# A change to a kernel

A Trainium2 kernel in Tile. Each change is traced through the code before it is run; then its result is given, and at the end why.

## The inputs

From the reference program:

~~~python
D_MODEL = 1024
BATCH = 1
SEQ = 2048
DEPTH = 1
D_MIX = D_MODEL
DN_WIDTH = D_MIX // 2
DN_HEADS = 4
DN_HEAD_DIM = DN_WIDTH // DN_HEADS
CONV_K = 4
DN_CHUNK = 64
SGU_WIDTH = D_MIX - DN_WIDTH
SGU_GROUPS = 4
SGU_GROUP_DIM = SGU_WIDTH // SGU_GROUPS
SGU_CHUNK = 128
IN_COLS = 4 * DN_WIDTH + 2 * DN_HEADS + 2 * SGU_WIDTH
MOE_GROUPS = 8
EXPERTS_PER_GROUP = 8
N_EXPERTS = MOE_GROUPS * EXPERTS_PER_GROUP
TOP_K = 2
D_EXPERT = D_MODEL // 2
MOE_BLOCK = 128
DEEPNORM_ALPHA = (2.0 * DEPTH) ** 0.25
DEEPNORM_BETA = (8.0 * DEPTH) ** -0.25
LN_EPS = 1e-5
RMS_EPS = 1e-6
kernel_name = "hybrid_deltanet_sgu_hmoe_deepnorm"
_first_inputs = setup_inputs
_narrow_inputs = setup_inputs
~~~

The reference program's inputs, by name, type and shape:

~~~text
x: float32 [1, 2048, 1024]
w_in: float32 [1, 1024, 3080]
conv_w: float32 [1, 4, 1536]
a_log: float32 [1, 4]
dt_bias: float32 [1, 4]
dn_norm_w: float32 [1, 128]
sgu_ln_g: float32 [1, 512]
sgu_ln_b: float32 [1, 512]
w_spatial: float32 [1, 4, 128, 128]
b_spatial: float32 [1, 4, 128]
w_out: float32 [1, 1024, 1024]
ln1_g: float32 [1, 1024]
ln1_b: float32 [1, 1024]
w_router_group: float32 [1, 1024, 8]
b_router_group: float32 [1, 8]
w_router_expert: float32 [1, 1024, 64]
b_router_expert: float32 [1, 64]
w_gate: float32 [1, 64, 1024, 512]
w_up: float32 [1, 64, 1024, 512]
w_down: float32 [1, 64, 512, 1024]
ln2_g: float32 [1, 1024]
ln2_b: float32 [1, 1024]
~~~

## The kernel

This version passes the check below. Parts that the changes do not touch are left out, as marked.

~~~python
import math
from contextlib import ExitStack
import numpy as np
import concourse.bass as bass
import concourse.tile as tile
from concourse import mybir
from concourse.masks import make_identity
F32 = mybir.dt.float32
FR = mybir.dt.float32r
BF = mybir.dt.bfloat16
I32 = mybir.dt.int32
U32 = mybir.dt.uint32
AF = mybir.ActivationFunctionType
OP = mybir.AluOpType
AX = mybir.AxisListType
PSUM = bass.MemoryType.PSUM
P = 128
D = 1024
S = 2048
NT = S // P
CH = 512
NCH = S // CH
TPC = CH // P
H = 4
KD = D // P
NE = 64
DE = 512
# ... lines 28 to 34 stand in the diff
    return ap.to_broadcast(shape)
def chain(*gens):
    for g in gens:
        yield from g
class Threads:
    def __init__(self):
        self.t = 0.0
        self.side = []
    def add(self, gen, prio, delay=0):
        s = [prio, self.t + delay, gen, True]
        self.side.append(s)
        self.side.sort(key=lambda x: x[0])
# ... lines 47 to 78 left out
class K:
    def __init__(self, tc, ins, out, scr):
        self.tc, self.nc, self.i, self.out, self.scr = tc, tc.nc, ins, out, scr
    def split(self, hi, lo, src):
        nc = self.nc
        nc.scalar.activation(hi, src, AF.Copy)
        nc.vector.tensor_tensor(lo, src, hi.bitcast(F32), OP.subtract)
    def mm3(self, out, xh, xl, wh, wl, start, stop):
        nc = self.nc
        nc.tensor.matmul(out, xh, wh, start=start, stop=False)
        nc.tensor.matmul(out, xh, wl, start=False, stop=False)
        nc.tensor.matmul(out, xl, wh, start=False, stop=stop)
    def consts(self, pool):
        nc = self.nc
        self.ident = pool.tile([P, P], F32, name="ident")
# ... lines 94 to 96 left out
    def rpow(self, out, in_, w):
        self.nc.gpsimd.tensor_tensor(out, in_, self.half[:, :w], OP.pow)
    def mixer(self, base, keep, moe_load):
        tc, nc, I = self.tc, self.nc, self.i
        ident = self.ident
        hb = [P, H, P]
        CB = 16
# ... lines 104 to 109 left out
        def pool(ctx, name, bufs, side, space=None):
            kw = {"space": space} if space is not None else {}
            return ctx.enter_context(tc.tile_pool(name=name, bufs=bufs, side=side, reuse_waits="tile", **kw))
        fp = pool(right, "m_f", 4, "right")
        tp = pool(right, "m_t", 2, "right")
        sp = pool(right, "m_s", 2, "right")
        psall = ExitStack()
        psb = pool(psall, "m_pb", 4, "left", PSUM)
        psd = pool(psall, "m_pd", 4, "left", PSUM)
        cp = pool(left, "m_c", 1, "left")
# ... lines 120 to 128 left out
        def rows(v):
            return bc(v.unsqueeze(2), hb)
# ... lines 131 to 136 left out
            def load(f):
                while f.next_load < len(f.src) and f.next_load < f.next_split + f.depth:
                    ap, n, width, dst = f.src[f.next_load]
                    r = f.wp.tile([P, f.width], F32, tag="raw", bufs=f.depth, name="wr")
                    rv = r[:, :n * width].rearrange("p (k n) -> p k n", k=n)
                    nc.sync.dma_start(rv, ap)
                    f.raw.append(rv)
                    f.next_load += 1
            def split(f):
                ap, n, width, dst = f.src[f.next_split]
                if dst is None:
                    hi = f.wp.tile([P, f.width], FR, tag="hi", bufs=f.parts, name="whi")[:, :n * width].rearrange("p (k n) -> p k n", k=n)
                    lo = f.wp.tile([P, f.width], FR, tag="lo", bufs=f.parts, name="wlo")[:, :n * width].rearrange("p (k n) -> p k n", k=n)
                else:
                    hi, lo = dst()
                f.load()
                self.split(hi, lo, f.raw.pop(0))
                f.out.append((hi, lo))
                f.next_split += 1
                f.load()
            def get(f):
                f.next_get += 1
                while f.next_split < min(f.limit, f.next_get + f.ahead):
                    f.split()
                return f.out.pop(0)
        GV = [(0, 4), (4, 4)]
        def xtile():
            return (xp.tile([P, 2, CH], FR, tag="xh", name="xh"), xp.tile([P, 2, CH], FR, tag="xl", name="xl"))
# ... lines 165 to 179 left out
        nc.gpsimd.affine_select(tri, ones, pattern=[[1, P]], compare_op=OP.is_ge, fill=0.0,
                                base=0, channel_multiplier=-1)
        gts = cp.tile([P, P], F32, name="gts")
        nc.gpsimd.affine_select(gts, ones, pattern=[[-1, P]], compare_op=OP.is_gt, fill=0.0,
                                base=0, channel_multiplier=1)
# ... lines 185 to 191 left out
        nc.sync.dma_start(sgg, I["sgu_g"])
        sgb = cp.tile([P, H], F32, name="sgb")
        nc.sync.dma_start(sgb, I["sgu_b"])
        dnw = cp.tile([P, 1], F32, name="dnw")
        nc.sync.dma_start(dnw, I["dn_w"])
        wsT = cp.tile(hb, F32, name="wsT")
# ... lines 198 to 204 stand in the diff
        id16 = cp.tile([P, CB, CB], F32, name="id16")
        hpos = cp.tile([P, 16], F32, name="hpos")
        carry = cp.tile([P, 12, 3], F32, name="carry")
        St = [sp.tile(hb, F32, name=f"S{z}", bufs=1) for z in range(2)]
# ... lines 209 to 215 stand in the diff
            nc.vector.memset(hpos, 0.5)
            for b in (16, 32, 64):
                t = cp.tile([P, P], F32, name=f"blk{b}")
                tv = t.rearrange("p (a c) -> p a c", c=b)
                nc.gpsimd.affine_select(tv, ones.rearrange("p (a c) -> p a c", c=b),
                                        pattern=[[-b, P // b], [0, b]], compare_op=OP.is_ge,
# ... lines 222 to 230 left out
            nc.gpsimd.affine_select(id16, bc(ones[:, 0:1].unsqueeze(2), [P, CB, CB]), pattern=[[1, CB], [-1, CB]],
                                    compare_op=OP.is_equal, fill=0.0, base=0, channel_multiplier=0)
            nc.scalar.activation(alog, alog, AF.Exp)
        def setup_cst():
            pr = psd.tile([P, 512], F32, tag="dn", name="prs")
            nc.tensor.matmul(pr, ones, wsT.rearrange("p g t -> p (g t)"), start=True, stop=True)
            for g in range(H):
# ... lines 238 to 247 stand in the diff
        def four(lhsT, rhs, name):
            p = psd.tile(hb, F32, tag="dn", name=name)
            for h in range(H):
                nc.tensor.matmul(p[:, h, :], lhsT(h), rhs(h), start=True, stop=True)
            return p
        def tfour(src, name):
            p = psd.tile(hb, F32, tag="dn", name=name)
# ... lines 255 to 269 left out
        def tokmajor(o, width, fin):
            ps = [psb.tile([P, 512], F32, tag="big", name="pz") for _ in range(TPC)]
            for k in range(KD):
                xpiece(o, k // 2)
                if k % 4 == 0:
                    hi, lo = o.feed.get()
# ... lines 276 to 282 left out
        def chmajor(o, fin, last=False):
# ... lines 284 to 287 left out
            ps = psb.tile([P, 512], F32, tag="big", name="pm")
# ... lines 289 to 379 left out
                mv = sp.tile([P, H, 2], F32, tag="mv", bufs=4, name="mv")
                for g in range(H):
                    st = sp.tile([P, 6], F32, tag="st", name="st")
                    nc.vector.bn_stats(st, o.vg[t][:, g * P:(g + 1) * P])
                    nc.vector.bn_aggr(mv[:, g, :], st)
                rs = sp.tile([P, H], F32, tag="rs", bufs=4, name="rs")
# ... lines 386 to 424 left out
            pg = psd.tile([P, 512], F32, tag="dn", name="pg")
# ... lines 426 to 438 left out
                pd = psd.tile([P, 512], F32, tag="dn", name="pd")
# ... lines 440 to 453 left out
            rk = o.rk = sp.tile(sh, F32, tag="rk", name="rk", bufs=1)
# ... lines 455 to 496 left out
            pr = sp.tile([P, CB, CB], F32, tag="pr", name="pr", bufs=1)
# ... lines 498 to 559 left out
                    T = fp.tile(hb, F32, tag="T", name="T")
# ... lines 561 to 589 left out
        def scan(o):
# ... lines 591 to 601 left out
            for t in range(TPC):
# ... lines 603 to 605 left out
                R = tp.tile(hb, F32, tag="R", bufs=1, name="R")
# ... lines 607 to 630 left out
        run = Threads()
# ... lines 632 to 645 left out
        cp2 = pool(base, "o_c", 1, "left")
        yp = pool(base, "o_y", 4, "left")
        wp2 = pool(base, "o_w", 2, "left")
        bp2 = pool(base, "o_b", 2, "left")
        sp2 = pool(base, "o_s", 1, "left")
        g1 = cp2.tile([P, D], F32, name="g1")
        nc.sync.dma_start(g1, I["ln1_g"].partition_broadcast(P))
        b1 = cp2.tile([P, D], F32, name="b1")
        nc.sync.dma_start(b1, I["ln1_b"].partition_broadcast(P))
        wr = cp2.tile([P, KD, 72], F32, name="wr")
        nc.sync.dma_start(wr, I["w_r"])
        br = cp2.tile([P, 72], F32, name="br")
# ... lines 658 to 667 stand in the diff
        nc.gpsimd.affine_select(lts, onesb, pattern=[[1, P]], compare_op=OP.is_gt, fill=0.0,
                                base=0, channel_multiplier=-1)
        eacc = cp2.tile([P, NE], BF, name="eacc")
        nc.vector.memset(eacc, 0.0)
        scat = []
        def ytile(kp, n):
            return lambda: (yp.tile([P, 2, CH], FR, tag="yh", name="yh").rearrange("p a (b n) -> p (a b) n", n=n),
                            yp.tile([P, 2, CH], FR, tag="yl", name="yl").rearrange("p a (b n) -> p (a b) n", n=n))
        units = [(c, 0, TPC) for c in range(NCH - 1)] + [(NCH - 1, t, 2) for t in range(0, TPC, 2)]
        pcs = []
        for c, t0, nt in units:
# ... lines 679 to 690 left out
        def main_c(o, side):
            c, t0, nt = o.unit
            kp, halves = 1024 // (nt * P), 1 if nt == TPC else 2
            o.xr, o.ln, o.done, yy = [], 0, 0, []
            o.st = sp2.tile([P, TPC, 2, 6], F32, tag="st", name="st2")
            def residual(t):
                rows_of.append((o, t))
                if len(rows_of) > NXR:
                    v, z = rows_of[-1 - NXR]
                    run.until(lambda: v.done > z)
                tt = c * TPC + t0 + t
                o.xr.append(bp2.tile([P, D], F32, tag="xr", bufs=NXR, name="xr"))
                nc.sync.dma_start(o.xr[t], I["x"][tt * P:(tt + 1) * P, :])
            for z in range(0, 2, halves):
                ps = [[psb.tile([P, 512], F32, tag="big", name="po2") for _ in range(halves)] for _ in range(nt)]
# ... lines 706 to 734 left out
        def norm(o):
            c, t0, nt = o.unit
            mv = sp2.tile([P, TPC, 2], F32, tag="mv", name="mv2")
            rs = sp2.tile([P, 2, TPC], F32, tag="rs", name="rs2")
            for t in range(nt):
                for z in range(2):
                    if z == 1 or nt < TPC:
                        nc.vector.bn_stats(o.st[:, t, z, :], o.xr[t][:, z * 512:(z + 1) * 512])
                nc.vector.bn_aggr(mv[:, t, :], o.st[:, t])
            nc.vector.tensor_scalar(rs[:, 0, :nt], mv[:, :nt, 1], LN_EPS, None, op0=OP.add)
            self.rpow(rs[:, 0, :nt], rs[:, 0, :nt], nt)
            yield 0, 1000
            nc.vector.scalar_tensor_tensor(rs[:, 1, :nt], mv[:, :nt, 0], -1.0, rs[:, 0, :nt], OP.mult, OP.mult)
            for t in range(nt + 1):
                if t < nt:
                    nc.scalar.activation(o.xr[t], o.xr[t], AF.Identity, bias=rs[:, 1, t:t + 1], scale=rs[:, 0, t:t + 1])
                if t > 0:
                    xr = o.xr[t - 1]
                    nc.vector.tensor_tensor(xr, xr, g1, OP.mult)
                    (nc.gpsimd if t % 2 else nc.vector).tensor_tensor(xr, xr, b1, OP.add)
                    o.ln = t
                yield 0, 700
        def logits(o):
            c, t0, nt = o.unit
            t0 += c * TPC
            o.pl = psd.tile([P, TPC, 72], F32, tag="dn", name="pl")
            for t, xr in enumerate(o.xr):
# ... lines 762 to 764 left out
                for z in range(2):
                    pt = tfour(lambda k: xr[:, (4 * z + k) * P:(4 * z + k + 1) * P], "pt")
                    nc.scalar.activation(hT[:, 4 * z:4 * z + 4, :], pt, AF.Copy)
                yield 880, 2500
                nc.sync.dma_start(self.scr["h"][(t0 + t) * P:(t0 + t + 1) * P, :], xr)
                o.done = t + 1
                for k in range(KD):
                    nc.tensor.matmul(o.pl[:, t, :], hT[:, k, :], wr[:, k, :], start=k == 0, stop=k == KD - 1)
                yield 1000, 0
        def route(o):
# ... lines 775 to 781 stand in the diff
            o = O()
            o.unit, o.before = unit, before
            if u == 2:
                run.finish(prev.sc)
                run.finish(*prev.outs)
                right.close()
                moe_load()
                keep["ring"] = {i: [] for i in range(2)}
                loads = [lambda i=i, k=k: keep["ring"][i].append(self.load1(i, k)) for i in range(2) for k in range(12)]
            run.main(main_c(o, run.add))
            before = o
# ... lines 793 to 804 stand in the diff
            return sp.tile([P, TPC, n], dt, tag=tag, name=tag)[:, :T]
        gm, gi = s3(8, "gm"), s3(8, "gi", U32)
        for t in range(T):
            nc.vector.max(gm[:, t, :], lg[:, t, 0:8])
            nc.vector.max_index(gi[:, t, :], gm[:, t, :], lg[:, t, 0:8])
        yield 0, 500
# ... lines 811 to 831 left out
        ee = s3(2, "ee")
# ... lines 833 to 844 left out
        pp = psd.tile([P, T, NE], F32, tag="dn", name="pp2")
        for t in range(T):
            nc.tensor.matmul(pp[:, t, :], lts, EB[:, t, :], start=True, stop=False)
            for v in range(t):
                nc.tensor.matmul(pp[:, t, :], onesb, EB[:, v, :], start=False, stop=False)
            nc.tensor.matmul(pp[:, t, :], onesb, eacc, start=False, stop=True)
        for t in range(T):
            nc.vector.tensor_tensor(eacc, eacc, EB[:, t, :], OP.add)
        pg = s3(1, "pg")
# ... lines 854 to 868 stand in the diff
        nc.vector.tensor_reduce(po[:, :, 0:1], E1, AX.X, OP.add)
        nc.vector.tensor_tensor(E2, E2, pp, OP.mult)
        nc.vector.tensor_reduce(po[:, :, 1:2], E2, AX.X, OP.add)
        yield 0, 500
# ... lines 873 to 895 stand in the diff
                scat.append(ins)
# ... lines 897 to 991 stand in the diff
            wrow = cp.tile([P, 12], F32, name="wrow")
            nc.gpsimd.iota(wrow, pattern=[[1, 12]], base=0, channel_multiplier=12, allow_small_or_imprecise_dtypes=True)
            nc.vector.tensor_tensor(bl, bl, el, OP.add)
            nc.vector.tensor_scalar(li, el, float(NE), float(S * NE), op0=OP.is_ge, op1=OP.mult)
# ... lines 996 to 1024 stand in the diff
                    i, k = todo.pop(0)
                    seg[i].ws.append(load1(i, k))
                    held[0] += 1
            def split():
                if queue:
                    i, k = queue.pop(0)
# ... lines 1031 to 1041 stand in the diff
                g.xh = tp.tile([P, KD, P], FR, tag="xh", name="exh")
                g.xl = tp.tile([P, KD, P], FR, tag="xl", name="exl")
                for z in range(2):
                    pt = ps_t.tile([P, 4, P], F32, tag="tr", name="ept")
                    for k in range(4):
# ... lines 1047 to 1055 stand in the diff
                    g.pu = ps_g.tile([P, DE], F32, tag="gu", name="pu3")
                hi_, lo_ = g.parts[k]
                self.mm3(g.pg, g.xh[:, k, :], g.xl[:, k, :], hi_[:, :DE], lo_[:, :DE], k == 0, k == KD - 1)
                self.mm3(g.pu, g.xh[:, k, :], g.xl[:, k, :], hi_[:, DE:], lo_[:, DE:], k == 0, k == KD - 1)
            def hidden(g):
                g.sg = tp.tile([P, DE], F32, tag="sg", name="sg")
                nc.scalar.activation(g.sg, g.pg, AF.Silu)
                nc.vector.tensor_tensor(g.sg, g.sg, g.pu, OP.mult)
            def hidden_t(g):
                if g is None:
                    return
                pt = ps_t.tile([P, 4, P], F32, tag="tr", name="hpt")
                for k in range(4):
# ... lines 1069 to 1082 stand in the diff
                if g is None:
# ... lines 1084 to 1182 stand in the diff
                    self.mixer(base, keep, lambda: self.ring(ring))
# ... lines 1184 to 1197 stand in the diff
    x = a["x"][0]
    o["x"] = x
    o["xT"] = x.T.reshape(KD, P, NCH, CH).transpose(2, 1, 0, 3)
    w = a["w_in"][0]
    order = np.r_[512:1024, 1024:1536, 0:512, 1536:2048, 2056:2568]
    o["w_q"] = w[:, order].reshape(KD, P, 20, P).transpose(2, 1, 0, 3)
    order = np.r_[2048:2056, 2568:3080]
    o["w_v"] = w[:, order].reshape(KD, P, 2, 260).transpose(2, 1, 0, 3)
    order = np.r_[512:1024, 1024:1536, 0:512]
# ... lines 1207 to 1217 left out
    dn = a["w_down"][0].reshape(NE, DE // P, P, D)
    o["w_e"] = np.concatenate([gu, dn], 1).transpose(0, 2, 1, 3)
    return {k: np.ascontiguousarray(v) for k, v in o.items()}
_IN_ORDER = ["x", "xT", "w_q", "w_v", "conv_w", "w_sp", "b_sp", "sgu_g", "sgu_b", "dn_w", "a_log", "dt_b", "w_out",
             "ln1_g", "ln1_b", "ln2_g", "ln2_b", "w_r", "b_r", "w_e"]
def kernel(**inputs):
    import concourse.bacc as _bacc
    from concourse.bass_utils import run_bass_kernel_spmd as _run
# ... lines 1226 to 1237 stand in the diff
~~~

## The check

Each version is built for the chip and then run in the instruction-level simulator with its race detector on. The run must end, and the outputs must be finite and agree with the reference within bounds. A version can fail by a data race, a semaphore race, a deadlock, NaN or inf, wrong values, a read of memory that it has not written, or a refusal by the build. The simulator fills memory that was never written with NaN and refuses most reads of bytes that still belong to an earlier tile. Tile gives a tile its slot at its first write; tiles of one tag take their slots in the order in which the code first writes them, while other ready work may be reordered; a deadlock over slots is found when the kernel is built.

## Change 1, to the kernel above

~~~diff
--- before.py
+++ after.py
@@ -28,7 +28,10 @@
 ALPHA = 2.0 ** 0.25
 LN_EPS = 1e-5
 RMS_EPS = 1e-6
-ORDER = [g * 8 + j for j in range(8) for g in range(8)]
+NF = 4
+NBIG = 5
+RUN = (NE - NF - NBIG) // NBIG
+BLOCKS = NF + NBIG * (RUN + 2)
 NR = 24
 SENT = 4096
 def bc(ap, shape):
@@ -198,7 +201,6 @@
         nc.sync.dma_start(wsT, I["w_sp"])
         cst = cp.tile(hb, F32, name="cst")
         nc.sync.dma_start(cst.rearrange("p g t -> p (g t)"), I["b_sp"].partition_broadcast(P))
-        zero = cp.tile([P, 512], F32, name="zero")
         fill = cp.tile([P, 512], I32, name="fill")
         blk = {P: ones}
         bm = {}
@@ -209,7 +211,6 @@
         def setup():
             nc.gpsimd.affine_select(wsT, wsT, pattern=[[0, H], [1, P]], compare_op=OP.is_ge, fill=0.0,
                                     base=0, channel_multiplier=-1)
-            nc.gpsimd.memset(zero, 0.0)
             nc.gpsimd.memset(fill, SENT)
             nc.vector.memset(carry, 0.0)
             nc.vector.memset(St[0], 0.0)
@@ -238,10 +239,6 @@
                 nc.vector.scalar_tensor_tensor(cst[:, g, :], pr[:, g * P:(g + 1) * P], sgb[:, g:g + 1], cst[:, g, :],
                                                OP.mult, OP.add)
         prefills = []
-        zb = bc(zero.unsqueeze(1), [P, 4, 512])
-        pv = self.out[:S, :].rearrange("(p r) c -> p (r c)", p=P)
-        for z in range(8):
-            prefills.append((pv[:, z * 2048:(z + 1) * 2048], zb))
         tv = self.scr["tab"].rearrange("(p r) c -> p (r c)", p=P)
         for z in range(2):
             prefills.append((tv[:, z * 2048:(z + 1) * 2048], bc(fill.unsqueeze(1), [P, 4, 512])))
@@ -658,10 +655,11 @@
         nc.sync.dma_start(br, I["b_r"].partition_broadcast(P))
         io64 = cp2.tile([P, NE], F32, name="io64")
         nc.gpsimd.iota(io64, pattern=[[1, NE]], base=0, channel_multiplier=0, allow_small_or_imprecise_dtypes=True)
-        tok = cp2.tile([P, NT], I32, name="tok")
-        nc.gpsimd.iota(tok, pattern=[[P, NT]], base=0, channel_multiplier=1)
-        tokm = cp2.tile([P, NT], F32, name="tokm")
-        nc.gpsimd.iota(tokm, pattern=[[P, NT]], base=-SENT, channel_multiplier=1, allow_small_or_imprecise_dtypes=True)
+        rec = cp2.tile([P, NT, 2, 4], I32, name="rec")
+        nc.gpsimd.iota(rec[:, :, :, 0], pattern=[[P, NT], [0, 2]], base=0, channel_multiplier=1)
+        nc.gpsimd.iota(rec[:, :, :, 2], pattern=[[2 * P, NT], [1, 2]], base=0, channel_multiplier=2)
+        for j in range(2):
+            nc.vector.memset(rec[:, :, j, 3].bitcast(F32), ALPHA if j == 0 else 0.0)
         onesb = cp2.tile([P, P], BF, name="onesb")
         nc.vector.memset(onesb, 1.0)
         lts = cp2.tile([P, P], BF, name="lts")
@@ -775,7 +773,7 @@
             c, t0, nt = o.unit
             lg = sp2.tile([P, TPC, 72], F32, tag="lg", name="lg")[:, :nt]
             nc.vector.tensor_tensor(lg, o.pl[:, :nt], bc(br.unsqueeze(1), [P, nt, 72]), OP.add)
-            yield from self.route(c * TPC + t0, lg, sp2, psd, io64, tok, tokm, onesb, lts, eacc, scat)
+            yield from self.route(c * TPC + t0, lg, sp2, psd, io64, rec, onesb, lts, eacc, scat)
         prev.sc = run.add(chain(attn(prev), scan(prev)), 0)
         before = None
         for u, unit in enumerate(units):
@@ -793,12 +791,72 @@
         while loads:
             loads.pop(0)()
         run.finish()
+        self.plan(keep, sp2, cp2, psd, io64, onesb, lts, eacc)
+        psall.close()
+    def plan(self, keep, sp, cp, psd, io64, onesb, lts, eacc):
+        nc = self.nc
+        LB = BLOCKS - NF
+        per = [P, NBIG, RUN + 2]
+        code = cp.tile(per, F32, name="pcode")
+        nc.gpsimd.iota(code[:, :, :RUN], pattern=[[RUN, NBIG], [1, RUN]], base=0, channel_multiplier=0,
+                       allow_small_or_imprecise_dtypes=True)
+        nc.gpsimd.iota(code[:, :, RUN:], pattern=[[1, NBIG], [0, 2]], base=1000, channel_multiplier=0,
+                       allow_small_or_imprecise_dtypes=True)
+        base = cp.tile(per, F32, name="pbase")
+        nc.gpsimd.iota(base[:, :, :RUN + 1], pattern=[[0, NBIG], [0, RUN + 1]], base=0, channel_multiplier=NE,
+                       allow_small_or_imprecise_dtypes=True)
+        nc.gpsimd.iota(base[:, :, RUN + 1:], pattern=[[0, NBIG], [0, 1]], base=P * NE, channel_multiplier=NE,
+                       allow_small_or_imprecise_dtypes=True)
+        nc.gpsimd.iota(keep["rows"][:, :NF], pattern=[[1, NF]], base=0, channel_multiplier=NE)
+        ecol = cp.tile([NE, P], BF, name="ecol")
+        nc.gpsimd.iota(ecol, pattern=[[0, P]], base=0, channel_multiplier=1, allow_small_or_imprecise_dtypes=True)
+        ep = cp.tile([NE, 1], F32, name="ep")
+        nc.gpsimd.iota(ep, pattern=[[0, 1]], base=0, channel_multiplier=1, allow_small_or_imprecise_dtypes=True)
+        other = cp.tile([NE, 1], F32, name="other")
+        nc.vector.tensor_scalar(other, ep, float(NF), None, op0=OP.is_ge)
         pc = psd.tile([P, NE], F32, tag="dn", name="pc")
         nc.tensor.matmul(pc, onesb, eacc, start=True, stop=True)
-        nc.vector.tensor_scalar(keep["nb"], pc, 127.0, None, op0=OP.add)
-        nc.sync.dma_start(keep["slots"], self.scr["tab"][0:P * NE, :].rearrange("(p e) c -> p e c", e=NE))
-        psall.close()
-    def route(self, t0, lg, sp, psd, io64, tok, tokm, onesb, lts, eacc, scat):
+        pcc = psd.tile([NE, 1], F32, tag="dn", name="pcc")
+        nc.tensor.matmul(pcc, eacc, onesb[:, 0:1], start=True, stop=True)
+        key = cp.tile([P, NE], F32, name="pkey")
+        nc.vector.scalar_tensor_tensor(key, pc, float(NE), io64, OP.mult, OP.subtract)
+        top = cp.tile([P, 8], F32, name="ptop")
+        nc.vector.max(top, key[:, NF:])
+        kc = cp.tile([NE, 1], F32, name="kc")
+        nc.vector.scalar_tensor_tensor(kc, pcc, float(NE), ep, OP.mult, OP.subtract)
+        fl = cp.tile([NE, 2], F32, name="fl")
+        nc.vector.tensor_scalar(fl[:, 1:2], kc, top[:NE, NBIG - 1:NBIG], None, op0=OP.is_ge)
+        nc.vector.tensor_tensor(fl[:, 1:2], fl[:, 1:2], other, OP.mult)
+        nc.vector.tensor_tensor(fl[:, 0:1], other, fl[:, 1:2], OP.subtract)
+        flb = cp.tile([NE, 2], BF, name="flb")
+        nc.vector.tensor_copy(flb, fl)
+        pr = psd.tile([NE, 2], F32, tag="dn", name="prk")
+        nc.tensor.matmul(pr, lts[:NE, :NE], flb, start=True, stop=True)
+        rk = cp.tile([NE, 2], F32, name="rk")
+        nc.vector.scalar_tensor_tensor(rk[:, 0:1], pr[:, 0:1], 1.0, fl[:, 0:1], OP.add, OP.mult)
+        nc.vector.scalar_tensor_tensor(rk[:, 1:2], pr[:, 1:2], 1001.0, fl[:, 1:2], OP.add, OP.mult)
+        cc = cp.tile([NE, 1], F32, name="cc")
+        nc.vector.scalar_tensor_tensor(cc, rk[:, 0:1], -1.0, rk[:, 1:2], OP.add, OP.add)
+        hit = cp.tile([NE, LB], BF, name="phit")
+        flat = "p a b -> p (a b)"
+        nc.vector.tensor_scalar(hit, code[:NE].rearrange(flat), cc, None, op0=OP.is_equal)
+        pp = psd.tile([P, LB], F32, tag="dn", name="pperm")
+        nc.tensor.matmul(pp, ecol, hit, start=True, stop=True)
+        nc.vector.tensor_copy(keep["perm"], pp[0:1, :])
+        nc.vector.tensor_tensor(keep["rows"][:, NF:], pp, base.rearrange(flat), OP.add)
+        nb, ov = cp.tile([P, NE], I32, name="nb"), keep["ov"]
+        nc.vector.tensor_scalar(nb, pc, 127.0, None, op0=OP.add)
+        nc.vector.tensor_scalar(nb, nb, 7, None, op0=OP.arith_shift_right)
+        nc.vector.tensor_copy(ov, nb)
+        nc.vector.tensor_scalar(keep["big"], key, top[:, NBIG - 1:NBIG], None, op0=OP.is_ge)
+        nc.vector.memset(keep["big"][:, :NF], 0.0)
+        nc.vector.tensor_scalar(ov, ov, -1.0, None, op0=OP.add)
+        nc.vector.tensor_tensor(ov, ov, keep["big"], OP.subtract)
+        nc.vector.tensor_scalar(ov, ov, 0.0, None, op0=OP.max)
+        t = cp.tile([P, 1], F32, name="nov")
+        nc.vector.tensor_reduce(t, ov, AX.X, OP.add)
+        nc.vector.tensor_copy(keep["n"], t)
+    def route(self, t0, lg, sp, psd, io64, rec, onesb, lts, eacc, scat):
         tc, nc = self.tc, self.nc
         T = lg.shape[1]
         def s3(n, tag, dt=F32):
@@ -854,15 +912,13 @@
         nc.vector.tensor_reduce(pg, ex, AX.X, OP.add)
         nc.vector.reciprocal(pg, pg)
         yield 500, 500
-        w2 = s3(2, "w2")
         r = s3(1, "r")
+        w2 = rec[:, t0:t0 + T, :, 1].bitcast(F32)
         nc.vector.tensor_scalar(r, d, 1.0, None, op0=OP.add)
         nc.vector.reciprocal(r, r)
-        nc.vector.tensor_tensor(w2[:, :, 0:1], r, pg, OP.mult)
-        nc.vector.tensor_tensor(w2[:, :, 1:2], d, w2[:, :, 0:1], OP.mult)
-        rec = sp.tile([P, TPC, 2, 4], I32, tag="rec", bufs=2, name="rec")[:, :T]
-        nc.vector.tensor_copy(rec[:, :, :, 0], bc(tok[:, t0:t0 + T].unsqueeze(2), [P, T, 2]))
-        nc.vector.tensor_copy(rec[:, :, :, 1].bitcast(F32), w2)
+        nc.vector.tensor_tensor(r, r, pg, OP.mult)
+        nc.vector.tensor_copy(w2[:, :, 0:1], r)
+        nc.vector.tensor_tensor(w2[:, :, 1:2], d, r, OP.mult)
         yield 0, 500
         po = s3(2, "po")
         nc.vector.tensor_tensor(E1, E1, pp, OP.mult)
@@ -873,23 +929,13 @@
         row = sp.tile([P, TPC, 2], I32, tag="row", bufs=2, name="row")[:, :T]
         rowv = s3(2, "rowv", I32)
         nc.vector.scalar_tensor_tensor(rowv, po, float(NE), ee, OP.mult, OP.add)
-        key, cf = s3(2, "key"), s3(2, "cf")
-        nc.vector.tensor_scalar(key, po, float(P), float(NE), op0=OP.is_ge, op1=OP.mult)
-        nc.vector.tensor_tensor(key, key, ee, OP.add)
-        nc.vector.tensor_tensor(cf[:, :, 0:1], key[:, :, 0:1], key[:, :, 1:2], OP.is_lt)
-        nc.vector.tensor_scalar(cf[:, :, 1:2], cf[:, :, 0:1], -1.0, 1.0, op0=OP.mult, op1=OP.add)
         yield 0, 500
-        tt = slice(t0, t0 + T)
-        nc.vector.scalar_tensor_tensor(rec[:, :, :, 2], cf[:, :, ::-1], float(S), bc(tokm[:, tt].unsqueeze(2), [P, T, 2]), OP.mult, OP.add)
-        nc.vector.tensor_scalar(rec[:, :, :, 2], rec[:, :, :, 2], SENT, None, op0=OP.add)
-        nc.vector.tensor_tensor(key, cf[:, :, ::-1], bc(tokm[:, tt].unsqueeze(2), [P, T, 2]), OP.mult)
-        nc.vector.tensor_scalar(rec[:, :, :, 3], key, float(SENT), None, op0=OP.add)
         for t in range(T):
             for j in range(2):
                 nc.gpsimd.tensor_copy(row[:, t, j:j + 1], rowv[:, t, j:j + 1])
                 ins = nc.gpsimd.indirect_dma_start(
                     out=self.scr["tab"], out_offset=bass.IndirectOffsetOnAxis(ap=row[:, t, j:j + 1].bitcast(U32), axis=0),
-                    in_=rec[:, t, j, :], in_offset=None)
+                    in_=rec[:, t0 + t, j, :], in_offset=None)
                 ins = getattr(ins, "ins", ins)
                 for other in scat:
                     tc.declare_no_dep(ins, other, reason="a row of the table belongs to one expert and one position")
@@ -897,95 +943,57 @@
     def phase3(self, ctx, keep):
         tc, nc, I = self.tc, self.nc, self.i
         LEAD = 3
+        NX = 3
+        NL = 33
+        NU = 6
         cp = ctx.enter_context(tc.tile_pool(name="p3c", bufs=1))
         wp = ctx.enter_context(tc.tile_pool(name="p3w", bufs=LEAD + 1))
         tp = ctx.enter_context(tc.tile_pool(name="p3t", bufs=2))
-        sp = ctx.enter_context(tc.tile_pool(name="p3s", bufs=4))
         ps_g = ctx.enter_context(tc.tile_pool(name="p3pg", bufs=4, space=PSUM))
         ps_d = ctx.enter_context(tc.tile_pool(name="p3pd", bufs=2, space=PSUM))
         ps_t = ctx.enter_context(tc.tile_pool(name="p3pt", bufs=2, space=PSUM))
         ident = self.ident
-        slots, nb = keep["slots"], keep["nb"]
-        NX = 3
-        NL = 33
-        NU = 6
-        g2 = cp.tile([P, D], F32, name="g2")
-        nc.sync.dma_start(g2, I["ln2_g"].partition_broadcast(P))
-        b2 = cp.tile([P, D], F32, name="b2")
-        nc.sync.dma_start(b2, I["ln2_b"].partition_broadcast(P))
         XG = [cp.tile([P, D], F32, name=f"XG{z}") for z in range(NX)]
         for z in range(NX):
             nc.vector.memset(XG[z], 0.0)
-        order = ORDER
-        sums = self.out[:S, :]
+        tix = cp.tile([P, BLOCKS + NU, 4], I32, name="tix")
+        lists = [cp.tile([P, NL + 1, 13], I32, name=f"lists{z}") for z in range(2)]
+        scatters = []
         def ioff(ap):
             return bass.IndirectOffsetOnAxis(ap=ap.bitcast(U32), axis=0)
-        def gather(xg, idx):
-            nc.gpsimd.indirect_dma_start(out=xg, out_offset=None, in_=self.scr["h"], in_offset=ioff(idx[:, 0:1]),
-                                         bounds_check=S - 1, oob_is_err=False)
-        scatters, gathers = [], []
-        def order_free(ins, i, others, every):
-            for j, other in others:
-                if every or (i - j) % 8:
-                    tc.declare_no_dep(ins, other, reason="other rows")
-        def start_f(i, xg, idx):
-            f = tp.tile([P, D], F32, tag="f", name="f", bufs=3)
-            nc.scalar.activation(f, xg, AF.Copy, scale=ALPHA)
-            if i is None or i >= 8:
-                ins = nc.gpsimd.indirect_dma_start(out=f, out_offset=None, in_=sums, in_offset=ioff(idx[:, 3:4]),
-                                                   bounds_check=S - 1, oob_is_err=False)
-                if i is not None:
-                    ins = getattr(ins, "ins", ins)
-                    order_free(ins, i, scatters, False)
-                    gathers.append((i, ins))
-            return f
-        def transp(xg):
-            a = tp.tile([P, KD, P], FR, tag="xh", name="exh")
-            b = tp.tile([P, KD, P], FR, tag="xl", name="exl")
-            for z in range(2):
-                pt = ps_t.tile([P, 4, P], F32, tag="tr", name="ept")
-                for k in range(4):
-                    nc.tensor.transpose(pt[:, k, :], xg[:, (4 * z + k) * P:(4 * z + k + 1) * P], ident)
-                zs = slice(4 * z, 4 * z + 4)
-                self.split(a[:, zs, :], b[:, zs, :], pt)
-            return a, b
-        lists = [cp.tile([P, NL + 1, 13], I32, name=f"lists{z}") for z in range(2)]
-        tix = cp.tile([P, 2 * NU + 1, 4], I32, name="tix")
-        nov = cp.tile([P, 1], I32, name="nov")
-        def table(ix, ls):
-            nc.gpsimd.indirect_dma_start(out=ix, out_offset=None, in_=self.scr["tab"], in_offset=ioff(ls[:, 12:13]),
+        def table(i, rows):
+            nc.gpsimd.indirect_dma_start(out=tix[:, i, :], out_offset=None, in_=self.scr["tab"], in_offset=ioff(rows),
                                          bounds_check=S * NE - 1, oob_is_err=False)
         def further():
-            ov = cp.tile([P, NE], F32, name="ov")
+            ov = keep["ov"]
             cum = [cp.tile([P, NE], F32, name=f"cum{z}") for z in range(2)]
-            nc.vector.tensor_scalar(nb, nb, 7, None, op0=OP.arith_shift_right)
-            nc.vector.tensor_copy(ov, nb)
-            nc.vector.tensor_scalar(ov, ov, -1.0, 0.0, op0=OP.add, op1=OP.max)
             src = ov
             for z in range(6):
                 d, n = cum[z % 2], 1 << z
                 nc.vector.tensor_copy(d[:, :n], src[:, :n])
                 nc.vector.tensor_tensor(d[:, n:], src[:, n:], src[:, :NE - n], OP.add)
                 src = d
-                yield
-            nc.vector.tensor_copy(nov, src[:, NE - 1:NE])
             el = cp.tile([P, NL + 1], F32, name="el")
             bl = cp.tile([P, NL + 1], F32, name="bl")
+            bb = cp.tile([P, NL + 1], F32, name="bb")
             li = cp.tile([P, NL + 1], F32, name="li")
             nc.gpsimd.iota(li, pattern=[[1, NL + 1]], base=0, channel_multiplier=0, allow_small_or_imprecise_dtypes=True)
+            io = cp.tile([P, NE], F32, name="io")
+            nc.gpsimd.iota(io, pattern=[[1, NE]], base=0, channel_multiplier=0, allow_small_or_imprecise_dtypes=True)
             for z in range(0, NL + 1, 8):
                 n = min(8, NL + 1 - z)
+                zz = slice(z, z + n)
                 t = tp.tile([P, 512], F32, tag="lt", name="lt", bufs=1).rearrange("p (l e) -> p l e", e=NE)[:, :n]
                 full = [P, n, NE]
-                nc.vector.tensor_tensor(t, bc(src.unsqueeze(1), full), bc(li[:, z:z + n].unsqueeze(2), full), OP.is_le)
-                yield
-                nc.vector.tensor_reduce(el[:, z:z + n], t, AX.X, OP.add)
-                yield
+                nc.vector.tensor_tensor(t, bc(src.unsqueeze(1), full), bc(li[:, zz].unsqueeze(2), full), OP.is_le)
+                nc.vector.tensor_reduce(el[:, zz], t, AX.X, OP.add)
                 nc.vector.tensor_tensor(t, t, bc(ov.unsqueeze(1), full), OP.mult)
-                yield
-                nc.vector.tensor_reduce(bl[:, z:z + n], t, AX.X, OP.add)
-                yield
+                nc.vector.tensor_reduce(bl[:, zz], t, AX.X, OP.add)
+                nc.vector.tensor_tensor(t, bc(io.unsqueeze(1), full), bc(el[:, zz].unsqueeze(2), full), OP.is_equal)
+                nc.vector.tensor_tensor(t, t, bc(keep["big"].unsqueeze(1), full), OP.mult)
+                nc.vector.tensor_reduce(bb[:, zz], t, AX.X, OP.add)
             nc.vector.scalar_tensor_tensor(bl, bl, -1.0, li, OP.mult, OP.add)
+            nc.vector.tensor_tensor(bl, bl, bb, OP.add)
             pt64 = cp.tile([P, 1], F32, name="pt64")
             nc.gpsimd.iota(pt64, pattern=[[0, 1]], base=P * NE, channel_multiplier=NE, allow_small_or_imprecise_dtypes=True)
             nc.vector.scalar_tensor_tensor(bl, bl, float(P * NE), bc(pt64, [P, NL + 1]), OP.mult, OP.add)
@@ -996,29 +1004,35 @@
             nc.vector.tensor_tensor(lists[0][:, :, 12], bl, li, OP.add)
             nc.vector.scalar_tensor_tensor(lists[0][:, :, :12], bc(el.unsqueeze(2), [P, NL + 1, 12]), float(P * 12),
                                            bc(wrow.unsqueeze(1), [P, NL + 1, 12]), OP.mult, OP.add)
-            nc.vector.memset(tix, SENT)
-            for l in range(2 * NU):
-                table(tix[:, l, :], lists[0][:, l, :])
-                yield
+            nc.vector.memset(tix[:, BLOCKS:, :], SENT)
         we = I["w_e"].rearrange("e p k n -> (e p k) n")
         def load1(i, k):
-            if i < NE:
+            if i < NF:
                 return self.load1(i, k)
             r = self.rp.tile([P, D], F32, tag="raw", name="er")
-            nc.gpsimd.indirect_dma_start(out=r, out_offset=None, in_=we, in_offset=ioff(lists[0][:, i - NE, k:k + 1]),
-                                         bounds_check=NE * P * 12 - 1, oob_is_err=False)
+            if i < BLOCKS:
+                if k == 0:
+                    expert[0] = nc.values_load(keep["perm"][0:1, i - NF:i - NF + 1], engines=[mybir.EngineType.SP],
+                                               min_val=0, max_val=NE - 1)
+                nc.sync.dma_start(r, I["w_e"][bass.ds(expert[0], 1), :, k, :].rearrange("a p n -> (a p) n"))
+            else:
+                nc.gpsimd.indirect_dma_start(out=r, out_offset=None, in_=we, in_offset=ioff(lists[0][:, i - BLOCKS, k:k + 1]),
+                                             bounds_check=NE * P * 12 - 1, oob_is_err=False)
             return r
-        def sl(i):
-            return slots[:, order[i], :] if i < NE else tix[:, i - NE, :]
+        expert = [None]
         class Seg:
             pass
-        def run(lo, hi, ring, extra=iter(())):
-            seg = {}
+        def run(lo, hi, ring):
+            seg, todo = {}, []
             for i in range(lo, hi):
                 g = seg[i] = Seg()
-                g.i, g.idx, g.ws, g.parts = i, sl(i), list(ring.get(i, ())), []
-            todo = [(i, k) for i in range(lo, hi) for k in range(len(seg[i].ws), 12)]
-            held = [sum(len(g.ws) for g in seg.values())]
+                g.i, g.idx, g.parts = i, tix[:, i, :], []
+                again = NF <= i < BLOCKS and (i - NF) % (RUN + 2) == RUN + 1
+                g.ws = seg[i - 1].ws if again else list(ring.get(i, ()))
+                g.keeps = NF <= i < BLOCKS and (i - NF) % (RUN + 2) == RUN
+                if not again:
+                    todo += [(i, k) for k in range(len(g.ws), 12)]
+            held = [sum(len(v) for v in ring.values())]
             queue = [(i, k) for i in range(lo, hi) for k in range(KD)]
             def loads():
                 while todo and held[0] < NR:
@@ -1031,11 +1045,17 @@
                     hi_, lo_ = wp.tile([P, D], FR, tag="hi", name="ehi"), wp.tile([P, D], FR, tag="lo", name="elo")
                     self.split(hi_, lo_, seg[i].ws[k])
                     seg[i].parts.append((hi_, lo_))
-                    held[0] -= 1
+                    if not seg[i].keeps:
+                        held[0] -= 1
                     loads()
+            def slots(g):
+                if g is not None:
+                    i = g.i
+                    table(i, keep["rows"][:, i:i + 1] if i < BLOCKS else lists[0][:, i - BLOCKS, 12:13])
             def rows(g):
                 if g is not None:
-                    gather(XG[g.i % NX], g.idx)
+                    nc.gpsimd.indirect_dma_start(out=XG[g.i % NX], out_offset=None, in_=self.scr["h"],
+                                                 in_offset=ioff(g.idx[:, 0:1]), bounds_check=S - 1, oob_is_err=False)
             def transp(g):
                 if g is None:
                     return
@@ -1047,9 +1067,10 @@
                         nc.tensor.transpose(pt[:, k, :], XG[g.i % NX][:, (4 * z + k) * P:(4 * z + k + 1) * P], ident)
                     zs = slice(4 * z, 4 * z + 4)
                     self.split(g.xh[:, zs, :], g.xl[:, zs, :], pt)
-            def sums_so_far(g):
+            def residual(g):
                 if g is not None:
-                    g.f = start_f(g.i if g.i < NE else None, XG[g.i % NX], g.idx)
+                    g.f = tp.tile([P, D], F32, tag="f", name="f", bufs=3)
+                    nc.scalar.activation(g.f, XG[g.i % NX], AF.Identity, scale=g.idx[:, 3:4].bitcast(F32))
             def gate_up(g, k):
                 if k == 0:
                     g.pg = ps_g.tile([P, DE], F32, tag="gu", name="pg3")
@@ -1069,14 +1090,14 @@
                     nc.tensor.transpose(pt[:, k, :], g.sg[:, k * P:(k + 1) * P], ident)
                 g.hT = tp.tile([P, 4, P], F32, tag="hT", name="hT3")
                 nc.scalar.activation(g.hT, pt, AF.Copy)
-                g.pd, g.st = [], sp.tile([P, 2, 6], F32, tag="st", name="st3")
+                g.pd = []
             def down(g, z):
                 if g is None:
                     return
                 g.pd.append(ps_d.tile([P, 512], F32, tag="dn", name="epd"))
                 for k in range(4):
                     nc.tensor.matmul(g.pd[z], g.hT[:, k, :], g.ws[8 + k][:, z * 512:(z + 1) * 512], start=k == 0, stop=k == 3)
-                if z == 1:
+                if z == 1 and not g.keeps:
                     held[0] -= 4
                     loads()
             def weigh(g, z):
@@ -1084,99 +1105,107 @@
                     return
                 zz = slice(z * 512, (z + 1) * 512)
                 nc.vector.scalar_tensor_tensor(g.f[:, zz], g.pd[z], g.idx[:, 1:2].bitcast(F32), g.f[:, zz], OP.mult, OP.add)
-                nc.vector.bn_stats(g.st[:, z, :], g.f[:, zz])
                 if z == 1:
-                    g.mv = sp.tile([P, 2], F32, tag="mv", name="mv3")
-                    nc.vector.bn_aggr(g.mv, g.st)
-                    g.rs = sp.tile([P, 2], F32, tag="rs", name="rs3")
-                    nc.vector.tensor_scalar(g.rs[:, 0:1], g.mv[:, 1:2], LN_EPS, None, op0=OP.add)
-                    self.rpow(g.rs[:, 0:1], g.rs[:, 0:1], 1)
-            def bias(g):
-                if g is not None:
-                    nc.vector.scalar_tensor_tensor(g.rs[:, 1:2], g.mv[:, 0:1], -1.0, g.rs[:, 0:1], OP.mult, OP.mult)
-            def norm(g):
-                if g is None:
-                    return
-                g.o = tp.tile([P, D], F32, tag="o", name="o3")
-                nc.scalar.activation(g.o, g.f, AF.Identity, bias=g.rs[:, 1:2], scale=g.rs[:, 0:1])
-                nc.gpsimd.tensor_tensor(g.o, g.o, g2, OP.mult)
-                nc.gpsimd.tensor_tensor(g.o, g.o, b2, OP.add)
-            def store(g):
-                if g is None:
-                    return
-                last = sp.tile([P, 1], I32, tag="last", name="last")
-                nc.vector.tensor_scalar(last, g.idx[:, 3:4], S, None, op0=OP.is_lt)
-                nc.vector.copy_predicated(g.f, bc(last, [P, D]), g.o)
-                ins = nc.gpsimd.indirect_dma_start(out=self.out, out_offset=ioff(g.idx[:, 2:3]), in_=g.f, in_offset=None,
-                                                   bounds_check=2 * S - 1, oob_is_err=False)
-                if g.i < NE:
+                    ins = nc.gpsimd.indirect_dma_start(out=self.scr["y"], out_offset=ioff(g.idx[:, 2:3]), in_=g.f,
+                                                       in_offset=None, bounds_check=2 * S - 1, oob_is_err=False)
                     ins = getattr(ins, "ins", ins)
-                    order_free(ins, g.i, scatters, True)
-                    order_free(ins, g.i, gathers, True)
-                    scatters.append((g.i, ins))
+                    for other in scatters:
+                        tc.declare_no_dep(ins, other, reason="a row belongs to one slot")
+                    scatters.append(ins)
             loads()
-            rows(seg[lo])
-            rows(seg.get(lo + 1))
+            for j in range(4):
+                slots(seg.get(lo + j))
+            for j in range(2):
+                rows(seg.get(lo + j))
             transp(seg[lo])
             for _ in range(LEAD):
                 split()
-            for i in range(lo, hi + 2):
-                g, before, behind, nxt = (seg.get(j) for j in (i, i - 1, i - 2, i + 1))
-                late = before is not None and before.i >= NE
+            for i in range(lo, hi + 1):
+                g, before, nxt = (seg.get(j) for j in (i, i - 1, i + 1))
                 for k in range(KD):
                     split()
-                    next(extra, None)
                     if k == 0:
-                        norm(behind)
-                    if k == 3:
-                        store(behind)
-                    if k == 3 and late:
-                        sums_so_far(before)
-                    if k == 4:
-                        rows(seg.get(i + 2))
+                        residual(g)
+                    if k == 1:
+                        slots(seg.get(i + 4))
                     if k == 2:
                         hidden_t(before)
-                        if g is not None and g.i < NE:
-                            sums_so_far(g)
+                        rows(seg.get(i + 2))
                     if k in (3, 4):
                         down(before, k - 3)
-                        if k == 4 and not late:
-                            weigh(before, 0)
+                    if k in (4, 5):
+                        weigh(before, k - 4)
                     if k == 5:
                         transp(nxt)
-                        if not late:
-                            weigh(before, 1)
-                    if k == 6 and late:
-                        weigh(before, 0)
-                        weigh(before, 1)
-                    if k == 7:
-                        bias(before)
                     if g is not None:
                         gate_up(g, k)
                 if g is not None:
                     hidden(g)
         with tc.manual_schedule():
-            run(0, NE + NU, keep["ring"], further())
+            run(0, BLOCKS, keep["ring"])
         reg = nc.alloc_registers("blocks")
-        nc.regs_load(reg, nov[0:1, 0:1])
+        nc.regs_load(reg, keep["n"][0:1, 0:1])
         n = nc.snap(reg, min_val=0, max_val=32)
+        with tc.If(n > 0):
+            with tc.manual_schedule():
+                scatters.clear()
+                further()
+                run(BLOCKS, BLOCKS + NU, {})
         with tc.If(n > NU):
-            with tc.manual_schedule():
-                run(NE + NU, NE + 2 * NU, {})
-        with tc.If(n > 2 * NU):
-            l = 2 * NU
-            with tc.For_i(l, n, 1):
+            with tc.For_i(NU, n, 1):
                 with tc.manual_schedule():
-                    table(tix[:, l, :], lists[0][:, l, :])
-                    run(NE + l, NE + l + 1, {})
+                    scatters.clear()
+                    nc.vector.tensor_copy(lists[1][:, :1], lists[0][:, NU:NU + 1])
+                    nc.vector.tensor_copy(lists[0][:, :1], lists[1][:, :1])
+                    run(BLOCKS, BLOCKS + 1, {})
                     nc.vector.tensor_copy(lists[1], lists[0])
                     nc.vector.tensor_copy(lists[0][:, :NL], lists[1][:, 1:])
+    def norm2(self, ctx):
+        tc, nc, I = self.tc, self.nc, self.i
+        cp = ctx.enter_context(tc.tile_pool(name="p4c", bufs=1))
+        yp = ctx.enter_context(tc.tile_pool(name="p4y", bufs=6))
+        sp = ctx.enter_context(tc.tile_pool(name="p4s", bufs=4))
+        g2 = cp.tile([P, D], F32, name="g2")
+        nc.sync.dma_start(g2, I["ln2_g"].partition_broadcast(P))
+        b2 = cp.tile([P, D], F32, name="b2")
+        nc.sync.dma_start(b2, I["ln2_b"].partition_broadcast(P))
+        y = self.scr["y"].rearrange("(t j) d -> t j d", j=2)
+        def stats(t):
+            f = yp.tile([P, 2, D], F32, tag="y", name="y4")
+            nc.sync.dma_start(f, y[t * P:(t + 1) * P])
+            o = f[:, 0, :]
+            nc.vector.tensor_tensor(o, o, f[:, 1, :], OP.add)
+            st, rs = sp.tile([P, 2, 6], F32, tag="st", name="st4"), sp.tile([P, 2], F32, tag="rs", name="rs4")
+            for z in range(2):
+                nc.vector.bn_stats(st[:, z, :], o[:, z * 512:(z + 1) * 512])
+            mv = sp.tile([P, 2], F32, tag="mv", name="mv4")
+            nc.vector.bn_aggr(mv, st)
+            nc.vector.tensor_scalar(rs[:, 0:1], mv[:, 1:2], LN_EPS, None, op0=OP.add)
+            self.rpow(rs[:, 0:1], rs[:, 0:1], 1)
+            return t, f, mv, rs
+        def apply(t, f, mv, rs):
+            o, q = f[:, 0, :], f[:, 1, :]
+            nc.vector.scalar_tensor_tensor(rs[:, 1:2], mv[:, 0:1], -1.0, rs[:, 0:1], OP.mult, OP.mult)
+            nc.scalar.activation(q, o, AF.Identity, bias=rs[:, 1:2], scale=rs[:, 0:1])
+            nc.vector.tensor_tensor(q, q, g2, OP.mult)
+            (nc.vector if t == NT - 1 else nc.gpsimd).tensor_tensor(q, q, b2, OP.add)
+            nc.scalar.dma_start(self.out[t * P:(t + 1) * P, :], q)
+        with tc.manual_schedule():
+            last = None
+            for t in range(NT):
+                v = stats(t)
+                if last is not None:
+                    apply(*last)
+                last = v
+            apply(*last)
     def run(self):
         tc = self.tc
         with ExitStack() as ctx:
             cp = ctx.enter_context(tc.tile_pool(name="base", bufs=1, side="left"))
             self.consts(cp)
-            keep = {"nb": cp.tile([P, NE], I32, name="nb"), "slots": cp.tile([P, NE, 4], I32, name="slots")}
+            keep = {"perm": cp.tile([1, BLOCKS - NF], I32, name="perm"), "rows": cp.tile([P, BLOCKS], I32, name="rows"),
+                    "ov": cp.tile([P, NE], F32, name="ov"), "big": cp.tile([P, NE], F32, name="big"),
+                    "n": cp.tile([P, 1], I32, name="n")}
             ring = ExitStack()
             with ExitStack() as base:
                 with tc.manual_schedule():
@@ -1184,14 +1213,14 @@
             with ExitStack() as c3:
                 self.phase3(c3, keep)
             ring.close()
+            with ExitStack() as c4:
+                self.norm2(c4)
     def ring(self, ctx):
         self.rp = ctx.enter_context(self.tc.tile_pool(name="p3r", bufs=NR, side="right", reuse_waits="tile"))
     def load1(self, i, k):
         r = self.rp.tile([P, D], F32, tag="raw", name="er")
-        self.nc.sync.dma_start(r, self.i["w_e"][ORDER[i], :, k, :])
+        self.nc.sync.dma_start(r, self.i["w_e"][i, :, k, :])
         return r
-    def load(self, i):
-        return [self.load1(i, k) for k in range(12)]
 def layout(inputs):
     a = {k: np.asarray(v) for k, v in inputs.items()}
     o = {}
@@ -1226,12 +1255,13 @@
     arrays = layout(inputs)
     nc = _bacc.Bacc("TRN2", target_bir_lowering=False, num_devices=1)
     ins = {k: nc.dram_tensor("in_" + k, v.shape, F32, kind="ExternalInput").ap() for k, v in arrays.items()}
-    out = nc.dram_tensor("out_0", (2 * S, D), F32, kind="ExternalOutput").ap()
+    out = nc.dram_tensor("out_0", (S, D), F32, kind="ExternalOutput").ap()
     with tile.TileContext(nc) as tc:
         scr = {"yT": tc.dram_tile([NCH, P, KD, CH], F32, name="scr_yT"),
                "h": tc.dram_tile([S, D], F32, name="scr_h"),
+               "y": tc.dram_tile([2 * S, D], F32, name="scr_y"),
                "blk": [tc.dram_tile([TPC * H, 8, 16, 16], F32, name=f"scr_blk{z}") for z in range(3)],
                "tab": tc.dram_tile([S * NE, 4], I32, name="scr_tab")}
         K(tc, ins, out, scr).run()
     r = _run(nc, [{"in_" + k: v for k, v in arrays.items()}], core_ids=[0])
-    return r.results[0]["out_0"][S:].reshape(1, S, D)
+    return r.results[0]["out_0"].reshape(1, S, D)
~~~

### Trace

1. Hunks in order.
   - Constants: ORDER goes; NF=4, NBIG=5, RUN=(64-4-5)//5=11, BLOCKS=4+5*13=69.
   - Mixer: `zero` and its eight prefills of `out` go; the two prefills of `tab` stay.
   - `tok`, `tokm` become one `rec` [P,16,2,4].
   - `plan` is new: four `dn` PSUM tiles, and the `perm`, `rows`, `ov`, `big`, `n` tiles.
   - `route`: writes weights into `rec` and drops the key/cf columns.
   - `phase3`: `tix` [P,75,4], tables gathered per block, weights by register, kept weights for big experts, scatter to `scr["y"]`, overflow under `If(n > 0)`.
   - `norm2` is new; `out` shrinks to S rows.

2. Are all four words of a record written before its scatter? Word 0 is 128t+p by `pattern=[[P, NT], [0, 2]]`, channel 1. Word 2 is 256t+2p+j, that is 2*token+j: first 0, last 256*15+254+1=4095. Word 3 is ALPHA for j=0 and 0.0 for j=1. Word 1 comes from `w2 = rec[:, t0:t0 + T, :, 1].bitcast(F32)`, with r*pg and d*r*pg, the same values as before. The scatter reads `rec[:, t0 + t, j, :]`, matching t0. Shapes [P,T,1] agree throughout.

3. Is `tab` full? 131072 rows over 128 partitions give 1024*4=4096 words; two prefills of 2048 cover them with 4096. The lines that drain `prefills` are left out, as are possible other uses of `zero`; the printed ones are removed together.

4. `plan` arithmetic. `key` = 64*count - e is distinct for every expert, so `top[:, 4]` selects exactly five of the 60 experts from 4 up. `kc` computes the same number down the partitions. `lts` is one where column > partition, so `prk` counts earlier members. For a small expert cc = (rank+1)-1 = rank, 0..54; for a big one -1+1001+rank = 1000..1004; for a fixed one -1. `code` holds 11a+b for b<11 and 1000+a twice. Every one of the 65 columns therefore hits exactly one expert: 5*11 small, 5 big twice. The bf16 operands hold 0..63, 0/1 and `eacc` counts of at most 16 per partition, all exact.

5. Are the operands legal? `pcc` is [64,1] from K=128; `pperm` is K=64, M=128, N=65, inside one bank. VectorE instructions reading `pc`, `pcc`, `pr` and `pp` have one PSUM tensor input each, which the Trainium skill's PSUM page requires: a second one would read as zeros. The GpSimd iotas write SBUF only. SBUF inputs all start at partition 0, so no quadrant mismatch arises. `vector.max` sees 60 elements.

6. Do the PSUM slots suffice? `dn` has 4 bufs; `pc`, `pcc`, `prk`, `pperm` take four. `pc` is read last for `nb`, after `pperm` was written, but nothing asks for a fifth. Earlier `dn` tiles had their last readers before `run.finish()` returned.

7. `rows`: columns 0..3 are 64p+e from the iota; others pp+64p, or pp+8192+64p for the second block. `rowv` is po*64+ee, so positions 0..127 and 128..255 are addressed right. The largest is under 131072, so no `tix` row of the first run is skipped by the bounds check.

8. Ring counting. `held` starts at 24 for blocks 0 and 1. Could `seg[i].ws[k]` be indexed before its load? A usual block releases 8 at its splits and 4 at `down`. Take blocks 15 (`(15-4)%13==11`, keeps) and 16 (again, shares the list). During 15: 4 tiles of block 14 plus 12 of block 15, leaving 8 for block 17; after `down(14)` all 12 of 17 fit. Block 16's splits return 8 and its `down` 4, so the twelve are returned exactly once. Block 17's first split falls at block 16, k=5, with its tiles loaded. The last period, blocks 67 and 68, ends with an empty queue. A load is emitted only after some tile's last reader was emitted, since block 15's decrements are suppressed by `if not seg[i].keeps`. No slot deadlock.

9. Does `expert[0]` match the block being loaded? `todo` is in order and skips again-blocks; every block from NF starts at k=0, because the ring holds only 0 and 1. `perm` column i-NF follows `code`'s order. The SP load of the register reads `perm`, written in `plan`. The range 0..63 agrees with `max_val`.

10. Pipeline buffers. At trip i, `rows(i+2)` writes XG[(i+2)%3], which is block i-1's buffer: its transposes were emitted at trip i-2 and `residual` at trip i-1, k=0. `slots(i+4)` is two trips ahead of its `rows`. The preamble does slots 0..3 and rows 0,1; trip 0 then does slots 4 and rows 2. Trip 69 has g None and finishes block 68. `f` with three bufs carries block i-1 until k=5. `hi`/`lo` with four bufs: split (i,k+3) reuses (i,k-1), already multiplied.

11. Empty slots: token 4096 exceeds S-1, so XG keeps zeros or finite old rows. Word 1 and word 3 as floats are tiny subnormals, so products stay finite. Row 4096 exceeds 2S-1=4095, so the scatter drops it.

12. Overflow. `ov` = max(nb-1-big,0), with `big` zero for fixed experts. bl = l - before + big, times 8192 plus 8192 + 64p + e: the second or third block, right. With every yield removed `further()` is a plain call. `memset(tix[:, BLOCKS:])` precedes the gathers; for l>=n the address is out of range and the sentinel stays. The `er` tiles for such l are skipped loads over used ring slots, so can they be refused? The former first run made the same skipped loads over the same ring in the passing version, with results discarded the same way. In the loop, list column 6 is moved to column 0, then the list shifts by one; trip l uses entry l. `lists` is first written inside one `If` and read in the next; n>6 implies n>0, though how the builder treats that tile is not shown.

13. Are all y rows written before `norm2` reads? Every (token, j) has one table entry, covered by block one, the big second, or an overflow block, n of them. ALPHA*h enters only with j=0, so y0+y1 is the full sum. Scatters go to distinct rows; the Trainium skill's DMA page says only a completion semaphore orders a dependent DMA, and the read of `scr["y"]` is a tracked reader. The `declare_no_dep` calls name only scatter pairs, not that read, as with `tab`.

14. `norm2` engines: add and statistics on VectorE, pow on GpSimd, `q` over the consumed second half, then the ACT store waiting on the b2 add. `y4` has 6 bufs with at most two live in code order. `half` sits in the base pool, still open. Space: g2, b2 and `o` leave phase 3, and `norm2` runs after the ring closes.

15. Weighing: no definite fault appears. The riskiest new access is the shared weight list of a big expert's second block, closed by `if not seg[i].keeps`. Residual doubt lies in tiles born inside an `If` and in the register loads under the manual schedule. The forecast is a pass.

Verdict before the run: it passes the check (chance of passing: 75 in 100).

### Result

The version passed the check.

## Why change 1 passed

A near version read memory that it had not written, or went out of bounds:

~~~text
RuntimeError: Attempt to read data for sbuf tensor rows_75 (id: 9) accessed memory that's uninitialized
~~~

From that version to this one:

~~~diff
--- before.py
+++ after.py
@@ -808,4 +808,5 @@
         nc.gpsimd.iota(base[:, :, RUN + 1:], pattern=[[0, NBIG], [0, 1]], base=P * NE, channel_multiplier=NE,
                        allow_small_or_imprecise_dtypes=True)
+        nc.gpsimd.iota(keep["rows"][:, :NF], pattern=[[1, NF]], base=0, channel_multiplier=NE)
         ecol = cp.tile([NE, P], BF, name="ecol")
         nc.gpsimd.iota(ecol, pattern=[[0, P]], base=0, channel_multiplier=1, allow_small_or_imprecise_dtypes=True)
~~~

The narrow place is `keep["rows"]`, a [P, 69] tile in which each column is the list of table rows for one block. `table(i, keep["rows"][:, i:i + 1] ...)` reads column i as gather offsets.

In `plan`, the addition of `pp` and `base` writes only `keep["rows"][:, NF:]`, columns 4 to 68. `code` and `base` have 5·13 = 65 columns and describe no block before NF. Columns 0 to 3 have one writer, `nc.gpsimd.iota(keep["rows"][:, :NF], pattern=[[1, NF]], base=0, channel_multiplier=NE)`. It gives 64p + e, the row for position p of expert e, matching `rowv` = po·64 + ee in `route`.

The near version lacks exactly that line, and its message reports an uninitialized read of `rows_75`. The first reader is likely `slots(seg.get(lo + j))` for j = 0 to 3 with lo = 0, which passes columns 0 to 3; the message names the tensor but no instruction.

The deciding rule, that memory never written may as a rule not be read, comes from the stated check and the message. On a chip, where the near version was not run, the four gathers would take whatever those bytes held as offsets; `bounds_check` drops only those out of range.

The trace in hindsight. The forecast was right. Step 7 decided it: it assigns columns 0..3 to the iota and the others to the addition, so all 69 columns have a writer before `table` reads them. The final step ranks the shared weight list first, but the near failure lay in step 7's place.



Step 12 closes the skipped loads partly on the former run's behaviour, and leaves open how the builder treats `lists` across the two `If` blocks. Step 3 rests on left-out lines for draining `prefills` and other uses of `zero`. The pass settles those doubts for the check's inputs as far as their paths were taken; whether any overflow block ran is not shown.

To carry over. When a tile used as gather offsets is filled by several writers over column ranges, list each range and check that their union covers every column the loop reads, especially the first blocks that a computed plan leaves out.
